# A change to a kernel

A Trainium2 kernel in Tile. Each change is traced through the code before it is run; then its result is given, and at the end why.

## The inputs

From the reference program:

~~~python
D_MODEL = 1024
BATCH = 1
SEQ = 512
DEPTH = 1
HEAD_DIM = 64
NA_HEADS = 8
NB_HEADS = 8
NB_KV_HEADS = 2
GRID_W = 64
NA_KH_MAX = 8
NA_KW = 16
WIN = 128
BLOCK = 128
ROPE_THETA = 10000.0
D_FF = 2816
EPS = 1e-6
WIDTH_A = NA_HEADS * HEAD_DIM
WIDTH_BQ = NB_HEADS * HEAD_DIM
WIDTH_BKV = NB_KV_HEADS * HEAD_DIM
D_IN = 3 * WIDTH_A + WIDTH_BQ + 2 * WIDTH_BKV + 2 * D_MODEL
SPLITS = (WIDTH_A, 2 * WIDTH_A, 3 * WIDTH_A,
          3 * WIDTH_A + WIDTH_BQ,
          3 * WIDTH_A + WIDTH_BQ + WIDTH_BKV,
          3 * WIDTH_A + WIDTH_BQ + 2 * WIDTH_BKV,
          3 * WIDTH_A + WIDTH_BQ + 2 * WIDTH_BKV + D_MODEL)
DEPTH_2 = 2
N_MIXERS = 2
CONV_K = 4
M_INNER = 2 * D_MODEL
M_HEADS = 4
M_DV = M_INNER // M_HEADS
M_DK = M_DV // 2
M_CHUNK = 64
R_WIDTH = 3 * D_MODEL // 2
R_BLOCKS = 8
R_BS = R_WIDTH // R_BLOCKS
LRU_C = 8.0
N_A = (DEPTH_2 + 1) // 2
N_B = DEPTH_2 // 2
_drawn_inputs = setup_inputs
def setup_inputs(seed=0):
    out = dict(first_inputs(seed))
    for name, value in second_inputs(seed + 1).items():
        if name != "x":
            out[name + "_2"] = value
    return out
def setup_inputs(seed=0):
    import zlib
    import numpy as np
    out = dict(_drawn_inputs(seed))
    spreads = {}
    factors = {'ffn1_norm': 3.975,
     'mix_norm': 8.0,
     'na_rpb': 5.038,
     'sink_logit': 8.0,
     'ffn2_norm': 4.755,
     'm_conv_b_2': 3.162,
     'm_b_i_2': 64.0,
     'm_skip_2': 3.59,
     'r_b_a_2': 55.734,
     'r_b_x_2': 29.102,
     'm_norm_w_2': 3.101}
    for name, (base, spread) in spreads.items():
        noise = np.random.default_rng([zlib.crc32(name.encode()), seed]).standard_normal(out[name].shape)
        drawn = base * np.exp(spread * noise) if base else spread * noise
        out[name] = __import__('jax').numpy.asarray(drawn.astype(out[name].dtype))
    for name, factor in factors.items():
        out[name] = (out[name] * factor).astype(out[name].dtype)
    return out
~~~

## The kernel

This version passes the check below. Parts that the changes do not touch are left out, as marked.

~~~python
from contextlib import ExitStack
import concourse.bass as bass
import concourse.tile as tile
from concourse import mybir
from concourse.masks import make_identity
from concourse._compat import with_exitstack
F32 = mybir.dt.float32
F32R = mybir.dt.float32r
AF = mybir.ActivationFunctionType
ALU = mybir.AluOpType
PSUM = bass.MemoryType.PSUM
P = 128
T = 512
D = 1024
KD = D // P
FF = 2816
KF = FF // P
EPS = 1e-6
NEG = -1e30
BIG = 3e38
WU = 1024
BOOST = 75
EVAC = 100
VEC = {}
_n = 0
for _name, _w in (
    ("g1", 8), ("gm", 8), ("g2", 8), ("gf", 8), ("l0", 8), ("l1", 8), ("fin", 8),
    ("mcw", 64), ("mcb", 16), ("mnw", 16), ("msk", 16),
    ("rcw", 48), ("rcb", 12), ("rba", 12), ("rbx", 12), ("lam", 12),
    ("sink", 8), ("bi", 1), ("bf", 1),
):
    VEC[_name] = (_n, _w)
    _n += _w
NVEC = _n
PAD = 414
@with_exitstack
def kernel_body(ctx: ExitStack, tc: tile.TileContext, a, out):
    nc = tc.nc
    V, S, G, PE = nc.vector, nc.scalar, nc.gpsimd, nc.tensor
    cp = ctx.enter_context(tc.tile_pool(name="cp", bufs=1))
    op = ctx.enter_context(tc.tile_pool(name="op", bufs=1))
    ap = ctx.enter_context(tc.tile_pool(name="ap", bufs=62))
    wp = ctx.enter_context(tc.tile_pool(name="wp", bufs=5))
    sp = ctx.enter_context(tc.tile_pool(name="sp", bufs=32))
    hp = ctx.enter_context(tc.tile_pool(name="hp", bufs=KD))
    rp = ctx.enter_context(tc.tile_pool(name="rp", bufs=2))
    vp = ctx.enter_context(tc.tile_pool(name="vp", bufs=5))
    dp = ctx.enter_context(tc.tile_pool(name="dp", bufs=12, space=bass.MemoryType.DRAM))
    pp = ctx.enter_context(tc.tile_pool(name="pp", bufs=4, space=PSUM))
    qp = ctx.enter_context(tc.tile_pool(name="qp", bufs=4, space=PSUM))
    def act_tile(dt=F32):
        return ap.tile([P, T], dt, tag="act", name="act")
    def bank():
        return pp.tile([P, T], F32, tag="bank", name="bank")
    def ctile(dt=F32):
        return ap.tile([P, T], dt, tag="act", name="chain")
    def cbank():
        return qp.tile([P, T], F32, tag="cbank", name="cbank")
    def small(n):
        return sp.tile([P, 16], F32, tag="small", name="small")[:, :n]
    def f(t):
        return t.bitcast(F32)
    vec = cp.tile([P, NVEC + PAD], F32, tag="vec", name="vec")
    S.dma_start(vec[:, :NVEC], a["vec"])
    def vc(name, i=0, n=None):
        o, w = VEC[name]
        return vec[:, o + i : o + i + (1 if n is None else n)]
    ident = cp.tile([P, P], F32, tag="ident", name="ident")
    make_identity(nc, ident)
    ones = op.tile([P, T], F32, tag="ones", name="ones")
    V.memset(ones, 1.0)
    warm = cp.tile([P, 1], F32, tag="warm", name="warm")
    S.activation(warm, ones[:, :1], AF.Silu)
    mhalf = cp.tile([P, 16], F32, tag="mhalf", name="mhalf")
    G.memset(mhalf, -0.5)
    def wload(src, cols=WU, adding=False):
        with tc.high_priority(offset=BOOST * (2 if adding else 1)):
            raw = wp.tile([P, WU], F32, tag="raw", name="raw", bufs=4)
            nc.sync.dma_start(raw[:, :cols], src)
            hi = wp.tile([P, WU], F32R, tag="hi", name="hi")
            S.copy(hi[:, :cols], raw[:, :cols])
            lo = wp.tile([P, WU], F32R, tag="lo", name="lo")
            if adding:
                S.activation(lo[:, :cols], f(hi[:, :cols]), AF.Copy, scale=-1.0)
                G.dma_start(lo[:, :cols], src, accum_op=ALU.add)
                return hi, lo
            V.tensor_tensor(lo[:, :cols], raw[:, :cols], f(hi[:, :cols]), op=ALU.subtract)
        return hi, lo
    with tc.high_priority(offset=1000):
        first = [wload(a["gu1"][0])]
    h = []
    for k in range(KD):
        t = hp.tile([P, T], F32, tag="h", name="h")
        with tc.high_priority(offset=1000):
            nc.sync.dma_start(t, a["xT"][k * P : (k + 1) * P, :])
        h.append(t)
    def mm3(ps, st, mv, start, stop):
        PE.matmul(ps, st[0], mv[0], start=start, stop=False)
        PE.matmul(ps, st[0], mv[1], start=False, stop=False)
        PE.matmul(ps, st[1], mv[0], start=False, stop=stop)
    def cut(pair, sl):
        return pair[0][:, sl], pair[1][:, sl]
    def split(x, mk=act_tile):
        hi = mk(F32R)
        S.copy(hi, x)
        lo = mk(F32R)
        V.tensor_tensor(lo, x, f(hi), op=ALU.subtract)
        return hi, lo
    def rowcol(t):
        return t.rearrange("p (r c) -> p r c", c=64)
    def colrow(t):
        return t.rearrange("p (c r) -> p r c", r=8)
    def operand(x, gain, perm=False):
        xs = []
        for k in range(KD):
            hi, lo = act_tile(F32R), act_tile(F32R)
            xi, hv, lv = (rowcol(x[k]), colrow(hi), colrow(lo)) if perm else (x[k], hi, lo)
            with tc.high_priority(offset=200):
                S.activation(hv, xi, AF.Copy, scale=gain[:, k : k + 1])
                V.scalar_tensor_tensor(lv, xi, gain[:, k : k + 1], f(hv), op0=ALU.mult, op1=ALU.subtract)
            xs.append((hi, lo))
        return xs
    def group(w, xs, ps=None, start=True, stop=True, base=0):
        if ps is None:
            ps = bank()
        n = len(xs)
        for k in range(n):
            c = (base + k) * P
            mm3(ps, cut(w, slice(c, c + P)), xs[k], start and k == 0, stop and k == n - 1)
        return ps
# ... lines 131 to 145 left out
        ps = cbank()
# ... lines 147 to 152 left out
    def rstd(ms):
        rs = small(4)
        V.tensor_scalar(rs, ms, 1.0 / D, EPS, op0=ALU.mult, op1=ALU.add)
        G.tensor_tensor(rs, rs, mhalf[:, :4], op=ALU.pow)
        return rs
    def rows(rs):
        ps = cbank()
        for b in range(4):
            PE.transpose(ps[:, b * P : (b + 1) * P], rs[:, b : b + 1].to_broadcast([P, P]), ident)
        rb = rp.tile([P, T], F32, tag="rb", name="rb")
        V.tensor_copy(rb, ps)
        return rb
    def opening(make, x, perm=False):
        gs = [make(0), make(1)]
        rs = rstd(sumsq(x, perm))
        gs.append(make(2))
        rb = rows(rs)
        gs.append(make(3))
        return gs, rs, rb
    def silu2(ps, rb):
        g = act_tile()
        with tc.high_priority(offset=EVAC):
            V.tensor_tensor(g, ps, rb, op=ALU.mult)
        S.activation(g, g, AF.Silu)
        return g
    def raw_load(parts, adds):
        raw = wp.tile([P, WU], F32, tag="raw", name="raw", bufs=4)
        c = 0
        for src in parts:
            n = src.shape[-1]
            nc.sync.dma_start(raw[:, c : c + n], src)
            c += n
        if adds is not None:
            G.dma_start(raw.rearrange("p (r c) -> p r c", r=2), adds.unsqueeze(1).to_broadcast([P, 2, T]),
                        accum_op=ALU.add)
        return raw
    def wsplit(raw):
        hi = wp.tile([P, WU], F32R, tag="hi", name="hi")
        S.copy(hi, raw)
        lo = wp.tile([P, WU], F32R, tag="lo", name="lo")
        V.tensor_tensor(lo, raw, f(hi), op=ALU.subtract)
        return hi, lo
    class Pair:
        def __init__(self, top, low, wide=False):
            self.top, self.low, self.w, self.wide = top, low, {}, wide
        def load(self):
            top, low = self.top, self.low
            with tc.high_priority(offset=BOOST):
                self.r2 = raw_load([low[:, T:], top[:, :T]], low[:, :T])
                self.r1 = raw_load([top], None)
        def halves(self, raw, one, two):
            hl = wsplit(raw)
            self.w[one], self.w[two] = cut(hl, slice(0, T)), cut(hl, slice(T, WU))
        def first(self):
            with tc.high_priority(offset=BOOST):
                self.halves(self.r1, "a11", "a12")
                self.halves(self.r2, "s1", "s3")
        def sums(self):
            r1, r2 = self.r1, self.r2
            with tc.high_priority(offset=BOOST):
                V.tensor_tensor(r2[:, :T], r2[:, :T], r1[:, :T], op=ALU.add)
                V.tensor_tensor(r2[:, T:], r2[:, :T], r1[:, T:], op=ALU.add)
                self.halves(r2, "s2", "s4")
        def last(self):
            with tc.high_priority(offset=BOOST):
                if self.wide:
                    t = wp.tile([P, WU], F32, tag="raw", name="raw", bufs=4)
                    hi, lo = (wp.tile([P, WU], F32R, tag=n, name=n) for n in ("hi", "lo"))
                else:
                    t, hi, lo = (vp.tile([P, T + 32], dt, tag="v", name="v") for dt in (F32, F32R, F32R))
                nc.sync.dma_start(t[:, :T], self.low[:, T:])
                S.copy(hi[:, :T], t[:, :T])
                V.tensor_tensor(lo[:, :T], t[:, :T], f(hi[:, :T]), op=ALU.subtract)
            self.w["a22"] = cut((hi, lo), slice(0, T))
    HT = T // 2
    L, R = slice(0, HT), slice(HT, T)
    def xhalves(x, gain, rb):
        b = {n: [] for n in ("b11", "b21", "b22", "t1", "t2", "t3", "t4")}
        def step(k):
            xn = []
            for i in (k, k + 4):
                t = act_tile()
                V.scalar_tensor_tensor(t, x[i], gain[:, i : i + 1], rb, op0=ALU.mult, op1=ALU.mult)
                xn.append(t)
            one, two = xn
            b1 = act_tile(F32R)
            S.copy(b1[:, L], one[:, L])
            V.tensor_tensor(b1[:, R], one[:, L], f(b1[:, L]), op=ALU.subtract)
            b["b11"].append((b1[:, L], b1[:, R]))
            b2 = split(two)
            b["b21"].append(cut(b2, L))
            b["b22"].append(cut(b2, R))
            t12, t34 = ctile(), ctile()
            V.tensor_tensor(t12[:, L], one[:, L], one[:, R], op=ALU.subtract)
            V.scalar_tensor_tensor(t12[:, R], t12[:, L], -1.0, two[:, R], op0=ALU.mult, op1=ALU.subtract)
            V.tensor_tensor(t34[:, L], two[:, R], one[:, R], op=ALU.subtract)
            V.scalar_tensor_tensor(t34[:, R], t12[:, R], -1.0, two[:, L], op0=ALU.mult, op1=ALU.subtract)
            for t, n in ((t12, ("t1", "t2")), (t34, ("t3", "t4"))):
                pr = split(t, ctile)
                b[n[0]].append(cut(pr, L))
                b[n[1]].append(cut(pr, R))
        return b, step
    def product(ps, w, xk):
        for k in range(4):
            mm3(ps, cut(w, slice(k * P, k * P + P)), xk[k], k == 0, k == 3)
    def quarters(t):
        return t.rearrange("p (r c) -> p r c", c=HT)
    def twice(t):
        return t.unsqueeze(1).to_broadcast([P, 2, HT])
    def pair_products(pair, b, nxt, between):
        w = pair.w
        if nxt:
            nxt.load()
        m = bank()
        product(m[:, L], w["a11"], b["b11"])
        p1 = ctile()
        with tc.high_priority(offset=EVAC):
            S.copy(p1[:, L], m[:, L])
        c1, c2 = cbank(), cbank()
        product(c1[:, L], w["a12"], b["b21"])
        if nxt:
            nxt.first()
        between(0)
        product(c2[:, L], w["s1"], b["t1"])
        product(c2[:, R], w["s3"], b["t3"])
        product(c1[:, R], w["s2"], b["t2"])
        one, two, v = act_tile(), act_tile(), act_tile()
        with tc.high_priority(offset=EVAC):
            V.tensor_tensor(quarters(one), quarters(c1), twice(p1[:, L]), op=ALU.add)
            V.tensor_tensor(quarters(v), quarters(c2), twice(one[:, R]), op=ALU.add)
            V.scalar_tensor_tensor(two[:, R], c2[:, R], 1.0, v[:, L], op0=ALU.mult, op1=ALU.add)
        between(1)
        c3 = bank()
        product(c3[:, L], w["s4"], b["b22"])
        if nxt:
            nxt.sums()
        product(c3[:, R], w["a22"], b["t4"])
        if nxt:
            nxt.last()
        with tc.high_priority(offset=EVAC):
            V.tensor_tensor(one[:, R], c3[:, L], v[:, L], op=ALU.add)
            V.tensor_tensor(two[:, L], c3[:, R], v[:, R], op=ALU.add)
        return one, two
    def hidden(pair, b, nxt, between):
        g, u = pair_products(pair, b, nxt, between)
        S.activation(g, g, AF.Silu)
        V.scalar_tensor_tensor(u, u, -1.0, g, op0=ALU.mult, op1=ALU.mult)
        return split(u)
    def ffn(x, gain, gu, dn, pre=None):
        xs = operand(x, gain)
        pre = pre or [wload(gu[0])]
        ws = pre
        pre, _, rb = opening(lambda n: group(ws[n] if n < len(ws) else wload(gu[n]), xs, (bank if n < 2 else cbank)()), x)
        def plain(j):
            pg, pu = pre[2 * j : 2 * j + 2] if j < 2 else [group(wload(gu[2 * j + i]), xs) for i in range(2)]
            s = silu2(pg, rb)
            u = act_tile()
            with tc.high_priority(offset=EVAC):
                V.tensor_tensor(u, pu, rb, op=ALU.mult)
            V.tensor_tensor(u, u, s, op=ALU.mult)
            return split(u)
        def down(o, w, base, us):
            ps = group(w, us, base=base)
            with tc.high_priority(offset=EVAC):
                V.scalar_tensor_tensor(x[o], ps, 0.5, x[o], op0=ALU.mult, op1=ALU.add)
        def down_two(o, k0):
            c = slice(k0 * P, k0 * P + T)
            with tc.high_priority(offset=BOOST):
                raw = raw_load([dn[o][:, c], dn[o + 1][:, c]], None)
                return wsplit(raw)
        b, step = xhalves(x, gain, rb)
        pr = [plain(0), plain(1)]
        for k in range(4):
            step(k)
        pr += [plain(2), plain(3)]
        def down_job(j):
            if j >= 20:
                return lambda i: None
            o, got, us = 2 * (j % 4), [], old
            def step(i):
                if i < 0:
                    got.append(down_two(o, 4 * (j // 4 - 1)))
                else:
                    down(o + i, got[0], 4 * i, us)
            return step
        cur = Pair(gu[8], gu[9])
# ... lines 339 to 355 left out
    def mixer(x):
        xs = operand(x, vc("gm", 0, 8), perm=True)
        win = a["win"]
        pre, rs, rb = opening(lambda n: group(wload(win[4 * (n % 2) + n // 2]), xs, (bank if n < 2 else cbank)()), x, True)
        def q_group(i):
            ps = pre[2 * i] if i < 2 else group(wload(win[i]), xs)
            t = act_tile()
            with tc.high_priority(offset=EVAC):
                V.scalar_tensor_tensor(t, ps, 0.125, rb, op0=ALU.mult, op1=ALU.mult)
            return t
        def k_group(i):
            ps = pre[2 * i + 1] if i < 2 else group(wload(win[4 + i]), xs)
            t = act_tile()
            with tc.high_priority(offset=EVAC):
                V.tensor_tensor(t, ps, rb, op=ALU.mult)
            return t
        def v_groups():
            vps = [bank() for _ in range(4)]
            for kk in range(4):
                w = wload(win[8 + kk])
                for b in range(4):
                    for j in range(2):
                        k = 2 * kk + j
                        mm3(vps[b], cut(xs[k], slice(b * P, b * P + P)), cut(w, slice(j * T, (j + 1) * T)),
                            k == 0, k == KD - 1)
            for b in range(4):
                t = vp.tile([P, T + 32], F32, tag="v", name="v")
                with tc.high_priority(offset=EVAC):
                    S.activation(t[:, :T], vps[b], AF.Copy, scale=rs[:, b : b + 1])
                va.append(t)
        rope_t = {}
        def rope_tables():
            for i in range(2):
                t = act_tile()
                S.dma_start(t, a["rope"][i])
                rope_t[i] = t
        def rope(ps, scale):
            t = act_tile()
            with tc.high_priority(offset=EVAC):
                V.scalar_tensor_tensor(rowcol(t), colrow(ps), scale, colrow(rb), op0=ALU.mult, op1=ALU.mult)
            r = act_tile()
            for q in range(4):
                s = q ^ 1
                nc.sync.dma_start(r[32 * q : 32 * q + 32, :], t[32 * s : 32 * s + 32, :])
            V.tensor_tensor(t, t, rope_t[0], op=ALU.mult)
            V.tensor_tensor(r, r, rope_t[1], op=ALU.mult)
            V.tensor_tensor(t, t, r, op=ALU.add)
            return t
        def kb_group():
            rope_tables()
            bk.append(rope(group(wload(win[16]), xs), 1.0))
        def qb_group(i):
            bq.append(rope(group(wload(win[12 + i]), xs), 0.125))
        def vb_group():
            ps = group(wload(win[17]), xs)
            t = act_tile()
            with tc.high_priority(offset=EVAC):
                V.tensor_tensor(rowcol(t), colrow(ps), colrow(rb), op=ALU.mult)
            pv = bank()
            for b in range(4):
                PE.transpose(pv[:, b * P : (b + 1) * P], t[:, b * P : (b + 1) * P], ident)
            vb = act_tile()
            S.copy(vb, pv)
            bv.append(vb)
        def gate(i):
            ps = group(wload(win[i]), xs)
            g = act_tile()
            with tc.high_priority(offset=EVAC):
                V.tensor_tensor(g, ps, rb, op=ALU.mult)
            S.activation(g, g, AF.Tanh, scale=0.5)
            return g
        def branch(br, o2, gts, y):
            w = wload(br[o2])
            for j in range(2):
                ps = group(w, y, base=4 * j)
                g = gts[2 * o2 + j]
                with tc.high_priority(offset=EVAC):
                    V.scalar_tensor_tensor(g, g, 1.0, ps, op0=ALU.add, op1=ALU.mult)
        def softmax(ps, n, e, bt, nm, sm, i, init):
            sx = ctile()
            V.tensor_tensor_reduce(sx[:, :n], ps, bt, scale=-1.0, scalar=init, op0=ALU.add, op1=ALU.min,
                                   accum_out=nm[:, i : i + 1])
            S.activation(e, sx[:, :n], AF.Exp, bias=nm[:, i : i + 1], scale=-1.0, accum_out=sm[:, i : i + 1])
        qc, kc, va, bk, bq, bv, ga, gb, ya, yb = ([] for _ in range(10))
        bias = {}
        def bias_tile(i):
            if i not in bias:
                bias[i] = ctile()
                S.dma_start(bias[i], a["bias"][i])
        def na_scores(i, hf):
# ... lines 446 to 502 left out
        def gqa_consts():
            m = ctile()
            G.memset(m[:, :384], 0.0)
            G.affine_select(m[:, 0:128], m[:, 0:128], pattern=[[1, 128]], compare_op=ALU.is_ge, fill=NEG,
                            base=0, channel_multiplier=-1)
            G.affine_select(m[:, 256:384], m[:, 256:384], pattern=[[-1, 128]], compare_op=ALU.is_ge, fill=NEG,
                            base=0, channel_multiplier=1)
            mask.append(m)
            t = cp.tile([P, 8], F32, tag="nsink", name="nsink")
            V.tensor_scalar(t, vc("sink", 0, 8), -1.0, None, op0=ALU.mult)
            nsink.append(t)
# ... lines 514 to 556 left out
        def gqa_out(nb, po):
            if not yb:
                yb.extend((act_tile(F32R), act_tile(F32R)) for _ in range(4))
            for i in range(4):
                hv, lv = (colrow(z)[:, 2 * nb : 2 * nb + 2, :] for z in yb[i])
                pi = rowcol(po)[:, 2 * i : 2 * i + 2, :]
                S.copy(hv, pi)
                V.tensor_tensor(lv, pi, f(hv), op=ALU.subtract)
        def add_gate(lst, i):
            lst.append(gate(i))
# ... lines 567 to 578 left out
        def fills(n=1):
            for _ in range(n):
                if fill:
                    fill.pop()()
        its = [(i, hf) for i in range(4) for hf in range(2)]
# ... lines 584 to 617 left out
    mixer(h)
    ffn(h, vc("g2", 0, 8), a["gu2"], a["dn2"])
    def mlstm(x):
        g0 = small(8)
        V.tensor_tensor(g0, vc("gf", 0, 8), vc("l0", 0, 8), op=ALU.mult)
        xs = operand(x, g0)
        with tc.high_priority(offset=BOOST):
            raw = wp.tile([P, WU], F32, tag="raw", name="raw", bufs=4)
            nc.sync.dma_start(raw, a["mif"])
            wf = wp.tile([P, WU], F32R, tag="hi", name="hi")
            S.copy(wf, raw)
            w2, r2 = (z.rearrange("p (k m) -> p k m", m=P)[:, :, 64:] for z in (wf, raw))
            V.tensor_tensor(w2, r2, f(w2), op=ALU.subtract)
        psf = cbank()
        for k in range(KD):
            for i in range(2):
                PE.matmul(psf, wf[:, k * P : (k + 1) * P], xs[k][i], start=k + i == 0, stop=k + i == KD)
        pre = [group(wload(a["mh"][0][0]), xs)]
        s1 = sumsq(x)
        s2 = sumsq(x, gain=vc("gf", 0, 8))
        pre += [group(wload(a["mh"][0][j]), xs) for j in (1, 2)]
        rs1 = rstd(s1)
        ms = small(4)
        V.tensor_tensor(ms, rs1, rs1, op=ALU.mult)
        V.tensor_tensor(ms, ms, s2, op=ALU.mult)
        rs = rstd(ms)
        V.tensor_tensor(rs, rs, rs1, op=ALU.mult)
        rsh = small(4)
        V.tensor_scalar(rsh, rs, 0.5, None, op0=ALU.mult)
        rb = rows(rs)
        neg = cp.tile([P, 64], F32, tag="neg", name="neg")
        V.tensor_scalar(neg, vc("mcw", 0, 64), -1.0, None, op0=ALU.mult)
        nwh = cp.tile([P, 16], F32, tag="nwh", name="nwh")
        V.tensor_copy(nwh, vc("mnw", 0, 16))
        skq = cp.tile([P, 16], F32, tag="skq", name="skq")
        V.tensor_copy(skq, vc("msk", 0, 16))
        R = slice(0, 4)
        gT, em, cT = (cp.tile([P, 16], F32, tag=n, name=n) for n in ("gT", "em", "cT"))
        def row():
            return ctile()[R, :]
        def row_sum(ps):
            t = ctile()
            S.copy(t[0:64, :], ps[64:128, :])
            V.tensor_tensor(t[0:64, :], ps[0:64, :], t[0:64, :], op=ALU.add)
            return t
        def gate_rows():
            it, ft = row(), row()
            pf = row_sum(psf)
            V.tensor_tensor(it, pf[0:4, :], rb[0:4, :], op=ALU.mult)
            V.tensor_scalar(it, it, vc("bi")[R], None, op0=ALU.add)
            V.tensor_tensor(ft, pf[32:36, :], rb[32:36, :], op=ALU.mult)
            V.tensor_scalar(ft, ft, vc("bf")[R], None, op0=ALU.add)
            ps = cbank()
            for b in range(4):
                PE.transpose(ps[:, 4 * b : 4 * b + 4], ft[:, b * P : (b + 1) * P], ident[R, R])
            fT, t = small(16), small(16)
            V.tensor_copy(fT, ps[:, :16])
            V.scalar_tensor_tensor(t, fT, -1.0, fT, op0=ALU.mult, op1=ALU.max)
            S.activation(t, t, AF.Exp, scale=-1.0)
            l = log1p(t, lambda: small(16))
            V.scalar_tensor_tensor(fT, fT, 0.0, l, op0=ALU.min, op1=ALU.subtract)
            ps = cbank()
            for b in range(4):
                PE.transpose(ps[R, b * P : (b + 1) * P], fT[:, 4 * b : 4 * b + 4], ident)
            ct, gt, cm = row(), row(), row()
            V.tensor_tensor_scan(ct, ones[R, :], ps[R, :], 0.0, op0=ALU.mult, op1=ALU.add)
            V.tensor_tensor(gt, it, ct, op=ALU.subtract)
            V.tensor_tensor_scan(cm, ones[R, :], gt, 0.0, op0=ALU.mult, op1=ALU.max)
            V.tensor_tensor(ct, ct, cm, op=ALU.add)
            ps = cbank()
            for i, t in enumerate((gt, ct, cm)):
                for b in range(4):
                    c = 16 * i + 4 * b
                    PE.transpose(ps[:, c : c + 4], t[:, b * P : (b + 1) * P], ident[R, R])
            V.tensor_copy(gT, ps[:, 0:16])
            S.activation(em, ps[:, 16:32], AF.Exp, scale=-1.0)
            V.tensor_copy(cT, ps[:, 32:48])
        def residual():
            rb1 = rows(rs1)
            for k in range(KD):
                V.scalar_tensor_tensor(x[k], x[k], vc("gf", k), rb1, op0=ALU.mult, op1=ALU.mult)
        st = [dict() for _ in range(4)]
        b, step = xhalves(x, g0, rb)
        def pair_of(n, hd, j):
            m = hd + 1 if n == "x" else hd
            c = j + (4 if n == "z" else 0)
            return Pair(a["mh"][m][c], a["mh"][m][c + 1], True)
        def pair_run(jobs):
            cur = pair_of(*jobs[0])
            cur.load()
            cur.first()
            cur.sums()
            cur.last()
            for i, (n, hd, j) in enumerate(jobs):
                if n is None:
                    hd()
                    continue
                more = [q for q in jobs[i + 1 :] if q[0]]
                nxt = pair_of(*more[0]) if more else None
                one, two = pair_products(cur, b, nxt, lambda i: None)
                cur = nxt
                if n == "z":
                    S.activation(one, one, AF.Silu)
                    S.activation(two, two, AF.Silu, scale=-1.0)
                    st[hd].setdefault("z2", []).extend((one, two))
                else:
                    s_ = st[hd + 1]
                    for t, sign in ((one, 1), (two, -1)):
                        hi, lo = act_tile(F32R), act_tile(F32R)
                        S.activation(hi, t, AF.Copy, scale=float(sign))
                        if sign > 0:
                            V.tensor_tensor(lo, t, f(hi), op=ALU.subtract)
                        else:
                            V.scalar_tensor_tensor(lo, t, -1.0, f(hi), op0=ALU.mult, op1=ALU.subtract)
                        s_.setdefault("xm", []).append((hi, lo))
                        s_.setdefault("xr", []).append((t, sign))
        def x_proj(hd):
            xm, xr = [], []
            for j in range(4):
                ps = pre.pop(0) if pre else group(wload(a["mh"][hd][j]), xs)
                t = act_tile()
                with tc.high_priority(offset=EVAC):
                    V.tensor_tensor(t, ps, rb, op=ALU.mult)
                xm.append(split(t))
                xr.append((t, 1))
            st[hd].update(xm=xm, xr=xr)
        def x_conv(hd):
            xc2, xcs = [], []
            for j, (t, sign) in enumerate(st[hd].pop("xr")):
                c = conv(t, "mcw", 16, "mcb", 4 * hd + j, neg if sign < 0 else None)
                S.activation(c, c, AF.Silu)
                xc2.append(c)
                xcs.append(split(c))
            st[hd].update(xc2=xc2, xcs=xcs)
        def v_proj(hd):
            xm = st[hd].pop("xm")
            vps = [bank() for _ in range(4)]
            for kk in range(2):
                w = wload(a["mh"][hd][14 + kk], adding=True)
                for b in range(4):
                    for j in range(2):
                        k = 2 * kk + j
                        mm3(vps[b], cut(xm[k], slice(b * P, b * P + P)), cut(w, slice(j * T, (j + 1) * T)),
                            k == 0, k == 3)
            vt = []
            for b in range(4):
                hi = vp.tile([P, T + 32], F32R, tag="v", name="v")
                lo = act_tile(F32R)
                with tc.high_priority(offset=EVAC):
                    S.copy(hi[:, :T], vps[b])
                    V.tensor_tensor(lo, vps[b], f(hi[:, :T]), op=ALU.subtract)
                G.memset(hi[:, T : T + 2].bitcast(F32), 1.0)
                vt.append((hi, lo))
            st[hd]["v"] = vt
        def qk_proj(hd):
            xcs = st[hd].pop("xcs")
            qk = []
            for i in range(2):
                w = wload(a["mh"][hd][12 + i], adding=True)
                w3 = tuple(z.rearrange("p (k m) -> p k m", k=4) for z in w)
                for m in range(2):
                    ps = bank()
                    for k in range(4):
                        mm3(ps, tuple(z[:, k, m * P : (m + 1) * P] for z in w3), xcs[k], k == 0, k == 3)
                    hi, lo = act_tile(F32R), act_tile(F32R)
                    scale = (1.0 / 16, 1.0)[i]
                    with tc.high_priority(offset=EVAC):
                        S.activation(hi, ps, AF.Copy, scale=scale)
                        V.scalar_tensor_tensor(lo, ps, scale, f(hi), op0=ALU.mult, op1=ALU.subtract)
                    qk.append((hi, lo))
            st[hd]["qk"] = qk
        def o_proj(hd):
            ops = [bank() for _ in range(4)]
            for kk in range(4):
                w = wload(a["mh"][hd][8 + kk])
                for b in range(4):
                    for j in range(2):
                        k = 2 * kk + j
                        mm3(ops[b], cut(xs[k], slice(b * P, b * P + P)), cut(w, slice(j * T, (j + 1) * T)),
                            k == 0, k == KD - 1)
            ot = []
            for b in range(4):
                t = ctile()
                with tc.high_priority(offset=EVAC):
                    S.activation(t, ops[b], AF.Tanh, scale=rsh[:, b : b + 1])
                if hd:
                    d = dp.tile([P, T], F32, tag="og", name="og")
                    nc.sync.dma_start(d, t)
                    t = d
                ot.append(t)
            st[hd]["o"] = ot
        def o_load(hd):
            for b_ in range(4):
                t = act_tile()
                nc.sync.dma_start(t, st[hd]["o"][b_])
                st[hd]["o"][b_] = t
        def scores(hd):
            qk = st[hd].pop("qk")
            ps = cbank()
            for b in range(4):
                c = 4 * b + hd
                PE.transpose(ps[:, b * P : (b + 1) * P], cT[:, c : c + 1].to_broadcast([P, P]), ident)
            cb = ctile()
            V.tensor_copy(cb, ps)
            sm = []
            for s in range(4):
                n = T - s * P
                ps = cbank()
                for k in range(2):
                    mm3(ps[:, :n], cut(qk[2 + k], slice(s * P, s * P + P)), cut(qk[k], slice(s * P, T)), k == 0, k == 1)
                e = ctile()
                V.tensor_scalar(e[:, :n], cb[:, s * P :], gT[:, 4 * s + hd : 4 * s + hd + 1], 0.0,
                                op0=ALU.subtract, op1=ALU.max)
                S.activation(e[:, :n], e[:, :n], AF.Exp, scale=-1.0)
                G.affine_select(e[:, :P], e[:, :P], pattern=[[1, P]], compare_op=ALU.is_ge, fill=0.0,
                                base=0, channel_multiplier=-1)
                V.tensor_tensor(e[:, :n], ps[:, :n], e[:, :n], op=ALU.mult)
                hi, lo = act_tile(F32R), act_tile(F32R)
                S.copy(hi[:, :n], e[:, :n])
                V.tensor_tensor(lo[:, :n], e[:, :n], f(hi[:, :n]), op=ALU.subtract)
                sm.append((hi, lo))
            st[hd]["sm"] = sm
        def numer(hd):
            sm, vt, qp = st[hd].pop("sm"), st[hd].pop("v"), st[hd]["o"]
            s1, s2, dn, ss = small(4), small(4), small(4), small(4)
            for b in range(4):
                pa, pb = cbank(), cbank()
                for s in range(b + 1):
                    wh, wl = cut(sm[s], slice((b - s) * P, (b - s) * P + P))
                    vh, vl = vt[s]
                    for ps, c0, c1, n in ((pa, 0, 256, 256), (pb, 256, 514, 258)):
                        PE.matmul(ps[:, :n], wh, vh[:, c0:c1], start=s == 0, stop=False)
                        PE.matmul(ps[:, :256], wh, vl[:, c0 : c0 + 256], start=False, stop=False)
                        PE.matmul(ps[:, :n], wl, vh[:, c0:c1], start=False, stop=s == b)
                V.tensor_copy(dn[:, b : b + 1], pb[:, 256:257])
                t = qp[b]
                V.scalar_tensor_tensor(t[:, :256], t[:, :256], 1.0, pa[:, :256], op0=ALU.add, op1=ALU.mult,
                                       accum_out=s1[:, b : b + 1])
                V.scalar_tensor_tensor(t[:, 256:], t[:, 256:], 1.0, pb[:, :256], op0=ALU.add, op1=ALU.mult,
                                       accum_out=s2[:, b : b + 1])
            V.tensor_tensor(s1, s1, s2, op=ALU.add)
            V.tensor_scalar(s1, s1, -1.0 / T, None, op0=ALU.mult)
            for b in range(4):
                t = ctile()
                S.activation(t, qp[b], AF.Square, bias=s1[:, b : b + 1], accum_out=ss[:, b : b + 1])
            w_ = small(4)
            V.scalar_tensor_tensor(dn, dn, -1.0, dn, op0=ALU.mult, op1=ALU.max)
            V.tensor_tensor(dn, dn, em.rearrange("p (b h) -> p h b", h=4)[:, hd, :], op=ALU.max)
            V.reciprocal(w_, dn)
            V.tensor_scalar(w_, w_, 0.5, None, op0=ALU.mult)
            V.tensor_tensor(ss, ss, w_, op=ALU.mult)
            V.tensor_tensor(ss, ss, w_, op=ALU.mult)
            V.tensor_scalar(ss, ss, 1.0 / T, EPS, op0=ALU.mult, op1=ALU.add)
            G.tensor_tensor(ss, ss, mhalf[:, :4], op=ALU.pow)
            V.tensor_tensor(w_, w_, ss, op=ALU.mult)
            for b in range(4):
                V.tensor_scalar(qp[b], qp[b], s1[:, b : b + 1], w_[:, b : b + 1], op0=ALU.add, op1=ALU.mult)
        def y_out(hd):
            qp, xc2, z2 = st[hd].pop("o"), st[hd].pop("xc2"), st[hd].pop("z2")
            ys = []
            for j in range(4):
                ps = cbank()
                for b in range(4):
                    PE.transpose(ps[:, b * P : (b + 1) * P], qp[b][:, j * P : (j + 1) * P], ident)
                i = 4 * hd + j
                S.activation(xc2[j], xc2[j], AF.Copy, scale=skq[:, i : i + 1])
                V.scalar_tensor_tensor(xc2[j], ps, nwh[:, i : i + 1], xc2[j], op0=ALU.mult, op1=ALU.add)
                V.tensor_tensor(xc2[j], xc2[j], z2[j], op=ALU.mult)
                ys.append(split(xc2[j], ctile))
            st[hd]["y"] = ys
        def out_proj(hd, o0=0, o1=4):
            ys = st[hd]["y"]
            for o2 in range(o0, o1):
                w = wload(a["mo"][hd][o2], adding=True)
                for j in range(2):
                    ps = group(w, ys, base=4 * j)
                    o = 2 * o2 + j
                    with tc.high_priority(offset=EVAC):
                        V.tensor_tensor(x[o], ps, x[o], op=ALU.add)
        x_proj(0)
        gate_rows()
        x_conv(0)
        for hd in range(4):
            o_proj(hd)
        for k in range(4):
            step(k)
        residual()
        v_proj(0)
        qk_proj(0)
        for hd in range(3):
            z = [("z", hd, 0), ("z", hd, 2)]
            xj = [("x", hd, 0), ("x", hd, 2)]
            scores(hd)
            if hd:
                o_load(hd)
            pair_run(z + [(None, lambda: numer(hd), 0)] + xj)
            y_out(hd)
            v_proj(hd + 1)
            x_conv(hd + 1)
            if hd < 2:
                out_proj(hd)
            else:
                pair_run([("z", 3, 0), ("z", 3, 2)])
            qk_proj(hd + 1)
        scores(3)
        o_load(3)
        out_proj(2, 0, 1)
        numer(3)
        out_proj(2, 1, 3)
        y_out(3)
        out_proj(2, 3, 4)
        out_proj(3)
    def log1p(y, mk):
        z = mk()
        V.tensor_scalar(z, y, 2.0, None, op0=ALU.add)
        V.reciprocal(z, z)
        V.tensor_tensor(z, z, y, op=ALU.mult)
        z2 = mk()
        V.tensor_tensor(z2, z, z, op=ALU.mult)
        p = mk()
        V.tensor_scalar(p, z2, 1.0 / 19, None, op0=ALU.mult)
        for d in range(17, 1, -2):
            V.scalar_tensor_tensor(p, p, 1.0 / d, z2, op0=ALU.add, op1=ALU.mult)
        V.scalar_tensor_tensor(p, p, 1.0, z, op0=ALU.add, op1=ALU.mult)
        V.tensor_scalar(p, p, 2.0, None, op0=ALU.mult)
        return p
    def conv(t, w, nt, b, i, taps=None):
        c = act_tile()
        taps = vc(w, 0, 4 * nt) if taps is None else taps
        def tap(j):
            return taps[:, j * nt + i : j * nt + i + 1]
        V.tensor_scalar(c, t, tap(3), vc(b, i), op0=ALU.mult, op1=ALU.add)
        for j in range(2, -1, -1):
            s = 3 - j
            V.scalar_tensor_tensor(c[:, s:], t[:, : T - s], tap(j), c[:, s:], op0=ALU.mult, op1=ALU.add)
        return c
    mlstm(h)
    def rglru(x):
        xs = operand(x, vc("l1", 0, 8))
        pre, _, rb = opening(lambda j: group(wload(a["rxr"][j]), xs, (bank if j < 2 else cbank)()), x)
# ... lines 958 to 963 left out
        S.activation(t, t, AF.Exp, scale=-1.0)
# ... lines 965 to 967 left out
        V.tensor_tensor(spl, spl, l, op=ALU.add)
        sp4, sp2 = small(12), small(12)
        V.tensor_scalar(sp4, spl, -4.0, None, op0=ALU.mult)
        V.tensor_scalar(sp2, spl, 2.0, None, op0=ALU.mult)
        blocks = ((0, 0), (1, 0), (0, 1), (1, 1), (2, 1), (1, 2), (2, 2))
        st = [dict() for _ in range(4)]
        def x_proj(p):
            xc, xcs = [], []
            for j in range(3):
                i = 3 * p + j
                ps = pre.pop(0) if pre else group(wload(a["rxr"][i]), xs)
                t = act_tile()
                with tc.high_priority(offset=EVAC):
                    V.tensor_tensor(t, ps, rb, op=ALU.mult)
                c = conv(t, "rcw", 12, "rcb", i)
                xc.append(c)
                xcs.append(split(c))
            st[p].update(xc=xc, xcs=xcs)
        def g_proj(p):
            st[p]["z2"] = [silu2(group(wload(a["rg"][3 * p + j]), xs), rb) for j in range(3)]
# ... lines 988 to 1004 left out
        def recur(p):
# ... lines 1006 to 1024 left out
            return ys
        def out_proj(hf, ys, o0=0, o1=KD):
            for o in range(o0, o1):
                ps = group(wload(a["ro"][hf][o], 6 * P), ys)
                with tc.high_priority(offset=EVAC):
                    V.scalar_tensor_tensor(x[o], ps, 0.5, x[o], op0=ALU.mult, op1=ALU.add)
# ... lines 1031 to 1072 left out
def layouts(inputs):
    import numpy as np
    i = {k: np.asarray(v) for k, v in inputs.items()}
    def kt(w):
        k, m = w.shape
        return np.ascontiguousarray(w.reshape(k // P, P, m).transpose(1, 0, 2)).reshape(P, -1)
    def cols(w):
        return [kt(w[:, c : c + P]) for c in range(0, w.shape[1], P)]
    def kpairs(w):
        return [kt(w[k : k + 2 * P]) for k in range(0, w.shape[0], 2 * P)]
# ... lines 1083 to 1089 left out
    a["win"] = np.stack(
        cols(w[:, 0:512]) + cols(w[:, 512:1024]) + kpairs(w[:, 1024:1536])
        + cols(w[:, 1536:2048][:, perm]) + cols(w[:, 2048:2304]) + cols(w[:, 2304:]))
    def two(w):
        c = cols(w)
        return np.stack([np.concatenate(c[j : j + 2], axis=1) for j in range(0, 8, 2)])
# ... lines 1096 to 1145 left out
    def pv(v):
        return v.reshape(-1, P).T
    def head4(v):
        o = np.zeros((P, 1), np.float32)
        o[:4, 0] = v
        return o
    parts = {
# ... lines 1153 to 1158 left out
        "lam": pv(i["r_lam_2"][0]), "sink": np.tile(i["sink_logit"][0][None, :], (P, 1)),
# ... lines 1160 to 1163 left out
def kernel(**inputs):
# ... lines 1165 to 1170 left out
    args = {
        k: nc.dram_tensor(f"in_{k}_dram", v.shape, mybir.dt.from_np(v.dtype), kind="ExternalInput").ap()
        for k, v in lay.items()
    }
    out = nc.dram_tensor("out_0_dram", (T, D), F32, kind="ExternalOutput").ap()
# ... lines 1176 to 1181 left out
~~~

## The check

Each version is built for the chip and then run in the instruction-level simulator with its race detector on. The run must end, and the outputs must be finite and agree with the reference within bounds. A version can fail by a data race, a semaphore race, a deadlock, NaN or inf, wrong values, a read of memory that it has not written, or a refusal by the build. The simulator fills memory that was never written with NaN and refuses most reads of bytes that still belong to an earlier tile. Tile gives a tile its slot at its first write; tiles of one tag take their slots in the order in which the code first writes them, while other ready work may be reordered; a deadlock over slots is found when the kernel is built. The race detector takes semaphore waits and drains, with what follows from them, as order. Queue order serves between TensorE's matmuls and transposes, except in the row-tile case below; on another engine it does not order a compute instruction's write after an earlier compute instruction's read, whatever the distance. It also counts as data races, when nothing orders them, two engines on one PSUM bank and 32-partition quadrant, reads included; two matmuls from different row tiles of one tiling mode into one bank and quadrant; and two Pool instructions in which different Q7 cores both read or both write the same 16 partitions, the cores being counted from each operand's start partition. A wait on an engine's compute instruction covers its earlier compute instructions. Most reads of SBUF or PSUM bytes last written under another tensor's name are refused, padding included.

## Change 1, to the kernel above

~~~diff
--- before.py
+++ after.py
@@ -39,13 +39,15 @@
     V, S, G, PE = nc.vector, nc.scalar, nc.gpsimd, nc.tensor
     cp = ctx.enter_context(tc.tile_pool(name="cp", bufs=1))
     op = ctx.enter_context(tc.tile_pool(name="op", bufs=1))
-    ap = ctx.enter_context(tc.tile_pool(name="ap", bufs=62))
+    ap = ctx.enter_context(tc.tile_pool(name="ap", bufs=40))
     wp = ctx.enter_context(tc.tile_pool(name="wp", bufs=5))
     sp = ctx.enter_context(tc.tile_pool(name="sp", bufs=32))
+    gp = ctx.enter_context(tc.tile_pool(name="gp", bufs=2))
     hp = ctx.enter_context(tc.tile_pool(name="hp", bufs=KD))
     rp = ctx.enter_context(tc.tile_pool(name="rp", bufs=2))
+    xp = ctx.enter_context(tc.tile_pool(name="xp", bufs=18))
     vp = ctx.enter_context(tc.tile_pool(name="vp", bufs=5))
-    dp = ctx.enter_context(tc.tile_pool(name="dp", bufs=12, space=bass.MemoryType.DRAM))
+    dp = ctx.enter_context(tc.tile_pool(name="dp", bufs=16, space=bass.MemoryType.DRAM))
     pp = ctx.enter_context(tc.tile_pool(name="pp", bufs=4, space=PSUM))
     qp = ctx.enter_context(tc.tile_pool(name="qp", bufs=4, space=PSUM))
     def act_tile(dt=F32):
@@ -53,7 +55,7 @@
     def bank():
         return pp.tile([P, T], F32, tag="bank", name="bank")
     def ctile(dt=F32):
-        return ap.tile([P, T], dt, tag="act", name="chain")
+        return xp.tile([P, T], dt, tag="chain", name="chain")
     def cbank():
         return qp.tile([P, T], F32, tag="cbank", name="cbank")
     def small(n):
@@ -276,11 +278,12 @@
         product(c2[:, L], w["s1"], b["t1"])
         product(c2[:, R], w["s3"], b["t3"])
         product(c1[:, R], w["s2"], b["t2"])
-        one, two, v = act_tile(), act_tile(), act_tile()
+        t = gp.tile([P, 2 * T], F32, tag="four", name="four")
+        v = act_tile()
         with tc.high_priority(offset=EVAC):
-            V.tensor_tensor(quarters(one), quarters(c1), twice(p1[:, L]), op=ALU.add)
-            V.tensor_tensor(quarters(v), quarters(c2), twice(one[:, R]), op=ALU.add)
-            V.scalar_tensor_tensor(two[:, R], c2[:, R], 1.0, v[:, L], op0=ALU.mult, op1=ALU.add)
+            V.tensor_tensor(quarters(t)[:, 0:4:3], quarters(c1), twice(p1[:, L]), op=ALU.add)
+            V.tensor_tensor(quarters(v), quarters(c2), twice(t[:, 3 * HT :]), op=ALU.add)
+            V.scalar_tensor_tensor(t[:, 3 * HT :], c2[:, R], 1.0, v[:, L], op0=ALU.mult, op1=ALU.add)
         between(1)
         c3 = bank()
         product(c3[:, L], w["s4"], b["b22"])
@@ -290,9 +293,8 @@
         if nxt:
             nxt.last()
         with tc.high_priority(offset=EVAC):
-            V.tensor_tensor(one[:, R], c3[:, L], v[:, L], op=ALU.add)
-            V.tensor_tensor(two[:, L], c3[:, R], v[:, R], op=ALU.add)
-        return one, two
+            V.tensor_tensor(t[:, HT : 3 * HT], c3, v, op=ALU.add)
+        return t[:, :T], t[:, T:]
     def hidden(pair, b, nxt, between):
         g, u = pair_products(pair, b, nxt, between)
         S.activation(g, g, AF.Silu)
@@ -385,8 +387,9 @@
                 va.append(t)
         rope_t = {}
         def rope_tables():
+            both = gp.tile([P, 2 * T], F32, tag="four", name="four")
             for i in range(2):
-                t = act_tile()
+                t = both[:, i * T : (i + 1) * T]
                 S.dma_start(t, a["rope"][i])
                 rope_t[i] = t
         def rope(ps, scale):
@@ -417,9 +420,15 @@
             vb = act_tile()
             S.copy(vb, pv)
             bv.append(vb)
+        room = []
         def gate(i):
             ps = group(wload(win[i]), xs)
-            g = act_tile()
+            if i < 20:
+                if not room:
+                    room.append(gp.tile([P, 2 * T], F32, tag="four", name="four"))
+                g = room[0][:, (i - 18) * T : (i - 17) * T]
+            else:
+                g = act_tile()
             with tc.high_priority(offset=EVAC):
                 V.tensor_tensor(g, ps, rb, op=ALU.mult)
             S.activation(g, g, AF.Tanh, scale=0.5)
@@ -645,12 +654,12 @@
         rsh = small(4)
         V.tensor_scalar(rsh, rs, 0.5, None, op0=ALU.mult)
         rb = rows(rs)
-        neg = cp.tile([P, 64], F32, tag="neg", name="neg")
-        V.tensor_scalar(neg, vc("mcw", 0, 64), -1.0, None, op0=ALU.mult)
         nwh = cp.tile([P, 16], F32, tag="nwh", name="nwh")
         V.tensor_copy(nwh, vc("mnw", 0, 16))
         skq = cp.tile([P, 16], F32, tag="skq", name="skq")
         V.tensor_copy(skq, vc("msk", 0, 16))
+        neg = cp.tile([P, 64], F32, tag="neg", name="neg")
+        V.tensor_scalar(neg, vc("mcw", 0, 64), -1.0, None, op0=ALU.mult)
         R = slice(0, 4)
         gT, em, cT = (cp.tile([P, 16], F32, tag=n, name=n) for n in ("gT", "em", "cT"))
         def row():
@@ -699,48 +708,49 @@
         st = [dict() for _ in range(4)]
         b, step = xhalves(x, g0, rb)
         def pair_of(n, hd, j):
-            m = hd + 1 if n == "x" else hd
             c = j + (4 if n == "z" else 0)
-            return Pair(a["mh"][m][c], a["mh"][m][c + 1], True)
+            return Pair(a["mh"][hd][c], a["mh"][hd][c + 1], True)
         def pair_run(jobs):
-            cur = pair_of(*jobs[0])
+            todo = [q for q in jobs if isinstance(q, tuple)]
+            cur = pair_of(*todo.pop(0))
             cur.load()
             cur.first()
             cur.sums()
             cur.last()
-            for i, (n, hd, j) in enumerate(jobs):
-                if n is None:
-                    hd()
+            for q in jobs:
+                if not isinstance(q, tuple):
+                    q()
                     continue
-                more = [q for q in jobs[i + 1 :] if q[0]]
-                nxt = pair_of(*more[0]) if more else None
+                n, hd, _ = q
+                nxt = pair_of(*todo.pop(0)) if todo else None
                 one, two = pair_products(cur, b, nxt, lambda i: None)
                 cur = nxt
-                if n == "z":
-                    S.activation(one, one, AF.Silu)
-                    S.activation(two, two, AF.Silu, scale=-1.0)
-                    st[hd].setdefault("z2", []).extend((one, two))
-                else:
-                    s_ = st[hd + 1]
-                    for t, sign in ((one, 1), (two, -1)):
-                        hi, lo = act_tile(F32R), act_tile(F32R)
-                        S.activation(hi, t, AF.Copy, scale=float(sign))
-                        if sign > 0:
-                            V.tensor_tensor(lo, t, f(hi), op=ALU.subtract)
-                        else:
-                            V.scalar_tensor_tensor(lo, t, -1.0, f(hi), op0=ALU.mult, op1=ALU.subtract)
-                        s_.setdefault("xm", []).append((hi, lo))
-                        s_.setdefault("xr", []).append((t, sign))
-        def x_proj(hd):
+                for t, sign in ((one, 1), (two, -1)):
+                    if n == "z":
+                        z = act_tile()
+                        S.activation(z, t, AF.Silu, scale=float(sign))
+                        st[hd].setdefault("z2", []).append(z)
+                        continue
+                    hi, lo = act_tile(F32R), act_tile(F32R)
+                    S.activation(hi, t, AF.Copy, scale=float(sign))
+                    if sign > 0:
+                        V.tensor_tensor(lo, t, f(hi), op=ALU.subtract)
+                    else:
+                        V.scalar_tensor_tensor(lo, t, -1.0, f(hi), op0=ALU.mult, op1=ALU.subtract)
+                    st[hd].setdefault("xm", []).append((hi, lo))
+                    st[hd].setdefault("xr", []).append((t, sign))
+        def x_first():
             xm, xr = [], []
             for j in range(4):
-                ps = pre.pop(0) if pre else group(wload(a["mh"][hd][j]), xs)
-                t = act_tile()
+                ps = pre.pop(0) if pre else group(wload(a["mh"][0][j]), xs)
+                if j % 2 == 0:
+                    four = gp.tile([P, 2 * T], F32, tag="four", name="four")
+                t = four[:, j % 2 * T : j % 2 * T + T]
                 with tc.high_priority(offset=EVAC):
                     V.tensor_tensor(t, ps, rb, op=ALU.mult)
                 xm.append(split(t))
                 xr.append((t, 1))
-            st[hd].update(xm=xm, xr=xr)
+            st[0].update(xm=xm, xr=xr)
         def x_conv(hd):
             xc2, xcs = [], []
             for j, (t, sign) in enumerate(st[hd].pop("xr")):
@@ -797,27 +807,25 @@
                             k == 0, k == KD - 1)
             ot = []
             for b in range(4):
-                t = ctile()
+                t = act_tile()
                 with tc.high_priority(offset=EVAC):
                     S.activation(t, ops[b], AF.Tanh, scale=rsh[:, b : b + 1])
-                if hd:
-                    d = dp.tile([P, T], F32, tag="og", name="og")
-                    nc.sync.dma_start(d, t)
-                    t = d
-                ot.append(t)
+                d = dp.tile([P, T], F32, tag="og", name="og")
+                nc.sync.dma_start(d, t)
+                ot.append(d)
             st[hd]["o"] = ot
         def o_load(hd):
-            for b_ in range(4):
+            for i in range(4):
                 t = act_tile()
-                nc.sync.dma_start(t, st[hd]["o"][b_])
-                st[hd]["o"][b_] = t
+                nc.sync.dma_start(t, st[hd]["o"][i])
+                st[hd]["o"][i] = t
         def scores(hd):
             qk = st[hd].pop("qk")
             ps = cbank()
             for b in range(4):
                 c = 4 * b + hd
                 PE.transpose(ps[:, b * P : (b + 1) * P], cT[:, c : c + 1].to_broadcast([P, P]), ident)
-            cb = ctile()
+            cb = vp.tile([P, T + 32], F32, tag="v", name="v")[:, :T]
             V.tensor_copy(cb, ps)
             sm = []
             for s in range(4):
@@ -825,7 +833,7 @@
                 ps = cbank()
                 for k in range(2):
                     mm3(ps[:, :n], cut(qk[2 + k], slice(s * P, s * P + P)), cut(qk[k], slice(s * P, T)), k == 0, k == 1)
-                e = ctile()
+                e = rp.tile([P, T], F32, tag="rb", name="rb")
                 V.tensor_scalar(e[:, :n], cb[:, s * P :], gT[:, 4 * s + hd : 4 * s + hd + 1], 0.0,
                                 op0=ALU.subtract, op1=ALU.max)
                 S.activation(e[:, :n], e[:, :n], AF.Exp, scale=-1.0)
@@ -883,7 +891,7 @@
                 S.activation(xc2[j], xc2[j], AF.Copy, scale=skq[:, i : i + 1])
                 V.scalar_tensor_tensor(xc2[j], ps, nwh[:, i : i + 1], xc2[j], op0=ALU.mult, op1=ALU.add)
                 V.tensor_tensor(xc2[j], xc2[j], z2[j], op=ALU.mult)
-                ys.append(split(xc2[j], ctile))
+                ys.append(split(xc2[j]))
             st[hd]["y"] = ys
         def out_proj(hd, o0=0, o1=4):
             ys = st[hd]["y"]
@@ -894,31 +902,30 @@
                     o = 2 * o2 + j
                     with tc.high_priority(offset=EVAC):
                         V.tensor_tensor(x[o], ps, x[o], op=ALU.add)
-        x_proj(0)
+        x_first()
         gate_rows()
-        x_conv(0)
         for hd in range(4):
             o_proj(hd)
-        for k in range(4):
-            step(k)
+            step(hd)
         residual()
         v_proj(0)
+        x_conv(0)
+        pair_run([("z", 0, 0)])
         qk_proj(0)
         for hd in range(3):
-            z = [("z", hd, 0), ("z", hd, 2)]
-            xj = [("x", hd, 0), ("x", hd, 2)]
+            nx = hd + 1
             scores(hd)
-            if hd:
-                o_load(hd)
-            pair_run(z + [(None, lambda: numer(hd), 0)] + xj)
+            o_load(hd)
+            xj = [("x", nx, 0), ("x", nx, 2)]
+            pair_run(([("z", hd, 0)] if hd else []) + [("z", hd, 2), lambda: numer(hd)] + xj)
             y_out(hd)
-            v_proj(hd + 1)
-            x_conv(hd + 1)
+            v_proj(nx)
+            x_conv(nx)
             if hd < 2:
                 out_proj(hd)
             else:
                 pair_run([("z", 3, 0), ("z", 3, 2)])
-            qk_proj(hd + 1)
+            qk_proj(nx)
         scores(3)
         o_load(3)
         out_proj(2, 0, 1)
~~~

### Trace

1. Hunks in diff order.
 - Pools: `ap` 62→40, new `gp` (tag "four", 2 slots of [P, 1024] F32), new `xp` (tag "chain", 18), `dp` 12→16.
 - `ctile`: now draws from `xp`, tag "chain".
 - `pair_products`: `one` and `two` become halves of one "four" tile; the two last adds merge.
 - `rope_tables` and `gate`: the rope tables share one "four" tile; gates 18 and 19 share another through `room`.
 - `neg`: moves below `skq`.
 - `pair_of`/`pair_run`: jobs are tuples or callables, x jobs carry the target head, and z results go to fresh act tiles.
 - `x_first`: replaces `x_proj(0)`, with its raw outputs in two "four" tiles.
 - `o_proj`/`o_load`: every head goes through DRAM.
 - `scores`: `cb` goes to tag "v", `e` to tag "rb".
 - `y_out`: splits into act tiles.
 - Driver: steps interleave with `o_proj`; `x_conv(0)` follows `v_proj(0)`; z job (0,0) runs before `qk_proj(0)`.

2. Space. Old: 62·2048 = 126976 bytes. New: 40·2048 + 18·2048 + 2·4096 = 81920 + 36864 + 8192 = 126976. The totals are equal, and the "v" and "rb" pools keep their sizes. `dp` is DRAM: 16·256 KiB = 4 MiB.

3. `pair_products` arithmetic. `quarters(t)` has rows 0..3 of 256; `[:, 0:4:3]` takes rows 0 and 3, shape [P,2,256], as do `quarters(c1)` and the broadcast `p1`. Row 0 is the old `one[L]`; row 3 holds the old temporary `one[R]`. `v` = c2 + row 3 in both halves. Row 3 is then overwritten with `c2[:, R]` + `v[:, L]`, the old `two[R]`. The merged add writes columns 256..767: c3[L]+v[L] into row 1 (`one[R]`), c3[R]+v[R] into row 2 (`two[L]`). All four quarters match and are written before any reader. Does each instruction keep at most one PSUM tensor input? Yes: c1, c2, c2, c3 respectively, the other input being SBUF.

4. Could an act, chain or four slot never come free? First writes of a tag follow code order, so code-order live counts that fit the slots rule it out. FFN chain: each `step` leaves two split pairs, 4 tiles; at k=3 there are 12 + t12 + t34 + 4 = 18, with t12 already finished at the last split. That fits 18. Afterwards 16 stay and `p1` makes 17.

5. FFN act: xs 16; during `plain(3)`, three earlier splits 6, b 12, then g, u, hi, lo 4: 38. `step(3)` holds 16+4+9+5 = 34. Later xs is gone and `v` is one tile. Four: `hidden` uses each t up into `split(u)`, so two slots do. The middle of the ffn driver is left out and not judged.

6. Mixer four: rope tables 1, `room` 1; no other printed line there takes a third. `gate` indices 18 and 19 give columns 0..511 and 512..1023. Each half is wholly written before its Tanh and its branch update. The act and chain counts in the left-out score, value and scheduling lines cannot be formed here.

7. mlstm start. xs 16 act; `x_first` adds xm 8: 24. Its tiles at j=0 and j=2 take both "four" slots, and `four` persists for j=1,3. They are last read in `x_conv(0)`. Does a pair product ask for "four" before that? `pair_run([("z", 0, 0)])` stands after `x_conv(0)`, so both are free. `gate_rows` uses six chain tiles, all finished before the first `step` in code order.

8. `o_proj(hd)`/`step(hd)`: at hd=3, 24 + 9 (three steps) + 4 transient t = 37. xs then ends; `step(3)` is 8+9+5 = 22. Chain again peaks at 18. The steps read x before `residual` rewrites it, an order tracked by tile accesses. `rb` is last read in `step(3)`, so `rb1` and later `e` have the two rp slots.

9. Head 0, act: b 12 + xm 8. `v_proj(0)` adds lo 4 (24), then xm goes (16). `x_conv(0)` adds c 4 and splits 8: 28. z(0,0): `v` 29, then two z: 30. `qk_proj(0)` adds 8: 38; xcs goes: 30. `scores(0)` adds sm 8: 38; qk goes: 30. `o_load` 34. z(0,2): v 35, then 36 with z. `numer` releases sm and v-lo: 24. The two x jobs add 8: 32, with v at most 33. `y_out` peaks at 34 and leaves b 12, xm 8, ys 8 = 28. All fit 40.

10. Four during the x jobs: (x,1,0) and (x,1,2) each keep t as `xr` until `x_conv(1)`. The z(0,2) tile ended at its second Silu, so two slots suffice, and no pair product comes before `x_conv(nx)`.

11. Middle and last heads. Head 1: `v_proj` 32→24, `x_conv` 36, `out_proj(0)` frees ys: 28, `qk_proj` 36→28, scores 36→28, o 32, two z jobs 36 plus one v. Head 2 is the tight one, since ys stays: b 12 + ys 8 + v-lo 4 + xc2 4 + xcs 8 = 36. z(3,0): 38. z(3,2): v makes 39; v and b end at the last products and add, before the last two z. Even keeping b, 40 is not exceeded. Then 28, `qk_proj(3)` 36, `scores(3)` 36. It closes with one to spare.

12. Other slots. "v": four vt from `v_proj` plus `cb` is 5 of 5; `Pair(..., True)` makes `last` use wp. `e`: two rotating slots, each finished by its split. Chain: 16 held plus `p1` or the Square tile. "hi"/"lo" in pair prefetch: three live plus two at `nxt.first()` is 5, an order unchanged here; `numer` loads no weights.

13. `pair_run` trip. For `[z(0,2), numer, x(1,0), x(1,2)]`, `todo` pops z(0,2) as cur, then x(1,0) and x(1,2) as nxt, then None; the callable is skipped. The single-job call ends with nxt None. z list order: (0,0) gives z2[0], z2[1]; (0,2) gives z2[2], z2[3]. `y_out(0)` pops four. x jobs write `st[nx]` from `mh[nx][j]`, formerly `mh[hd + 1]`. The sign −1 goes through Silu's scale as before.

14. Does `o_load(0)` read written bytes? `o_proj(0)` stores all [P, T] of each d. A dependent DMA needs the first one's completion semaphore, as the Trainium skill's DMA page states; Tile tracks accesses to the dp tile and generates that wait. `cb` is written over all T columns before its slices are read; the 32 spare columns are untouched. `e[:, :n]` is written before `affine_select` on the first 128 columns, and n ≥ 128.

15. PSUM: `step` uses none; `o_proj` takes four banks after `x_first` drains `pre`. `scores` and `numer` keep their cbank use. Moving `neg` leaves its write ahead of its first read in `x_conv(1)`.

16. Rglru's `recur` and its driver are left out, so its demand on act 40 and chain 18 is open, like the mixer's. Every printed count fits, several exactly (chain 18, "v" 5), which points to sizes fitted to this code.

17. Forecast: no fault found. The riskiest access is the "four" tile kept as `xr` across `y_out` and `v_proj`; it closes on `x_conv(nx)` preceding the next `pair_run`. The remaining risk is a slot deadlock in unseen mixer or rglru lines.

Verdict before the run: it passes the check (chance of passing: 80 in 100).

### Result

The version passed the check. It also gave the right result on a Trainium2 chip.

## Why change 1 passed

A near version deadlocked:

~~~text
DeadlockException: Deadlock detected!
Tile four_14195 (needed by I-14197, InstTensorTensor from kernel.py::284) is waiting for a slot of tag 'four' (without tag= or offset=, a tile's tag is its name) of pool 'gp' (bufs=2); all of that tag's slots are held by four_13935, four_14065.
Tile cbank_14342 (needed by I-14343, InstMatmult from kernel.py::889) is waiting for a slot of tag 'cbank' (without tag= or offset=, a tile's tag is its name) of pool 'qp' (bufs=4); all of that tag's slots are held by cbank_14137, cbank_14138, cbank_14257, cbank_14258.
[cut]
~~~

From that version to this one:

~~~diff
--- before.py
+++ after.py
@@ -918,6 +918,5 @@
             o_load(hd)
             xj = [("x", nx, 0), ("x", nx, 2)]
-            pair_run(([("z", hd, 0)] if hd else []) + [("z", hd, 2), lambda: numer(hd)] + xj
-                     + ([("z", 3, 0), ("z", 3, 2)] if hd == 2 else []))
+            pair_run(([("z", hd, 0)] if hd else []) + [("z", hd, 2), lambda: numer(hd)] + xj)
             y_out(hd)
             v_proj(nx)
@@ -925,4 +924,6 @@
             if hd < 2:
                 out_proj(hd)
+            else:
+                pair_run([("z", 3, 0), ("z", 3, 2)])
             qk_proj(nx)
         scores(3)
~~~

The easiest place to break is tag "four", which has two slots. Each x job's `t` stays live through `st[hd].setdefault("xr", []).append((t, sign))` until `x_conv(nx)` pops it, so two x jobs fill both slots. No pair product may come between them and that conv. In the new code none does: `x_conv(nx)` precedes `pair_run([("z", 3, 0), ("z", 3, 2)])`. A z tile is released sooner, because `S.activation(z, t, AF.Silu, scale=float(sign))` copies it to an act tile.

The near version appended both z jobs to the run holding the x jobs of head 3. Its message shows four_13935 and four_14065 holding the tag while four_14195, needed by an InstTensorTensor, waits. Likely these are the two x results and the z(3,0) product. The four cbanks held are likely `c1, c2` of the two z products; they cannot drain, and the waiting InstMatmult fits a `y_out` transpose. `x_conv(3)` stood behind this: its act tiles are first written after the blocked product's `v`, and tiles of one tag are first written in code order. That rule comes from the check's description; the full slots come from the message.

The trace in hindsight. Steps 10 and 17 decided it: two "four" tiles kept as `xr`, with no pair product before `x_conv(nx)`.

Steps 4, 8 and 16 miscount the chain: "12 + t12 + t34 + 4 = 18" includes t12, which is already released; the printed peak is 17, so no printed count fits "chain 18" exactly. Step 9, "`y_out` peaks at 34": it is 33, since z2[j] ends before the split. Step 11, "36 plus one v": v makes 35 and is gone before the count reaches 36. Other act counts also run high, none of them unsafely. In step 5, `g` ends before the split, so 38 is at most 37. In step 8, xs ends before `o_proj(3)` writes its `t`, so the printed peak is 35, in `step(2)`. In steps 9 and 11, `v_proj`, `qk_proj` and `scores` read xm, xcs and qk for the last time before their last new tiles are written: the 24 and both 38s of step 9 are 20, 36 and 36, and in step 11 the 32 of `v_proj` is 28 and each 36 of `qk_proj` and `scores` is 34.

The pass settles that the left-out ffn, mixer and rglru lines, open in steps 5, 6 and 16, fit the new pools.

To carry over. When results move to a small-slot tag, list which ones outlive their producer and check that, in code order, their last reader precedes the next request that would exceed the slots, or that it can be reordered ahead of that request, with nothing to hold it back, such as its data, a slot it needs, a tag's first-write order or a fixed engine order; here `x_conv(nx)` must precede the next `pair_run`.
